# A change to a kernel

A Trainium2 kernel in raw Bass. Each change is traced through the code before it is run; then its result is given, and at the end why.

## The inputs

From the reference program:

~~~python
D_MODEL = 2048
BATCH = 1
SEQ = 512
DEPTH = 1
CHUNK = 64
Q_BLOCK = 128
SB_HEADS = 8
SB_HEAD_DIM = 128
SB_WIDTH = SB_HEADS * SB_HEAD_DIM
SA_HEADS = 8
SA_HEAD_DIM = 128
SA_WIDTH = SA_HEADS * SA_HEAD_DIM
IDX_HEADS = 16
IDX_DIM = 64
TOPK_MAX = 256
RMS_EPS = 1e-6
IN_WIDTH = 4 * SB_WIDTH + 4 * SA_WIDTH + IDX_HEADS * IDX_DIM + IDX_DIM + IDX_HEADS + 2 * D_MODEL
kernel_name = "hybrid_stickbreak_dsa_gated_block"
_drawn_inputs = setup_inputs
def setup_inputs(seed: int = 0) -> dict:
    key = jax.random.key(seed)
    ks = jax.random.split(key, 7)
    x = jax.random.normal(ks[0], (BATCH, SEQ, D_MODEL), jnp.float32)
    norm_gain = 1.0 + 0.01 * jax.random.normal(ks[1], (DEPTH, D_MODEL), jnp.float32)
    w_in = jax.random.normal(ks[2], (DEPTH, D_MODEL, IN_WIDTH), jnp.float32) * D_MODEL ** -0.5
    w_branch_sb = jax.random.normal(ks[3], (DEPTH, SB_WIDTH, D_MODEL), jnp.float32) * SB_WIDTH ** -0.5
    w_branch_sa = jax.random.normal(ks[4], (DEPTH, SA_WIDTH, D_MODEL), jnp.float32) * SA_WIDTH ** -0.5
    w_out = jax.random.normal(ks[5], (DEPTH, D_MODEL, D_MODEL), jnp.float32) * D_MODEL ** -0.5
    final_norm_gain = 1.0 + 0.01 * jax.random.normal(ks[6], (D_MODEL,), jnp.float32)
    return {"x": x, "norm_gain": norm_gain, "w_in": w_in, "w_branch_sb": w_branch_sb,
            "w_branch_sa": w_branch_sa, "w_out": w_out, "final_norm_gain": final_norm_gain}
def setup_inputs(seed=0):
    import zlib
    import numpy as np
    out = dict(_drawn_inputs(seed))
    spreads = {}
    factors = {'norm_gain': 3.462, 'final_norm_gain': 5.574}
    for name, (base, spread) in spreads.items():
        noise = np.random.default_rng([zlib.crc32(name.encode()), seed]).standard_normal(out[name].shape)
        drawn = base * np.exp(spread * noise) if base else spread * noise
        out[name] = __import__('jax').numpy.asarray(drawn.astype(out[name].dtype))
    for name, factor in factors.items():
        out[name] = (out[name] * factor).astype(out[name].dtype)
    return out
~~~

## The kernel

This version passes the check below. Parts that the changes do not touch are left out, as marked.

~~~python
from contextlib import ExitStack
import concourse.bass as bass
from concourse import mybir
D_MODEL, SEQ = 2048, 512
HEADS, HD = 8, 128
IDX_HEADS, IDX_DIM = 16, 64
TOPK = min(256, SEQ // 4)
EPS = 1e-6
P = 128
QT = SEQ // P
KT = D_MODEL // P
CW = 512
# ... lines 13 to 15 left out
BIG = 1e30
# ... lines 17 to 25 left out
WK = [SEQ - P * i for i in range(QT)]
OK = [sum(WK[:i]) for i in range(QT)]
WQ = [P * (i + 1) for i in range(QT)]
OQ = [sum(WQ[:i]) for i in range(QT)]
TRI = sum(WK)
SMALL = 1024
def build(nc, x, norm_gain, w_in, w_branch_sb, w_branch_sa, w_out, final_gain, out):
    F, R, I = mybir.dt.float32, mybir.dt.float32r, mybir.dt.int32
    ALU, ACT, AX = mybir.AluOpType, mybir.ActivationFunctionType, mybir.AxisListType
    ds = bass.ds
    place = {}
    def at(name, shape, dt, offset):
        return nc.alloc_sbuf_tensor_at(name, [P] + shape, dt, offset=offset)
    top = [(nc.sbuf_base + 31) // 32 * 32]
    def region(name, size):
        place[name] = top[0]
        top[0] += size
        return place[name]
    TILE = 4 * SEQ
    region("u_hi", KT * TILE)
    region("u_lo", KT * TILE)
    region("area", 32 * TILE)
    region("stage", 2 * 2 * TILE)
    region("w_hi", RING * 2 * TILE)
    region("w_lo", RING * 2 * TILE)
# ... lines 51 to 57 stand in the diff
    u_lo = at("u_lo", [KT, SEQ], R, place["u_lo"])
    hres = at("hres", [QT, D_MODEL], F, place["u_hi"])
    area = at("area", [32, SEQ], F, place["area"])
    area_r = at("area_r", [32, SEQ], R, place["area"])
    xs = at("xs", [QT, D_MODEL], F, place["area"])
    stage = at("stage", [2, 2, CW], F, place["stage"])
    w_hi = at("w_hi", [RING, 2, CW], R, place["w_hi"])
    w_lo = at("w_lo", [RING, 2, CW], R, place["w_lo"])
    qh, ql, kh, kl, vh, vl = [at(n, [SEQ], R, work + i * TILE)
                              for i, n in enumerate(["qh", "ql", "kh", "kl", "vh", "vl"])]
    x_hi = at("x_hi", [TRI], R, work + 6 * TILE)
# ... lines 69 to 76 stand in the diff
    ixw_lo = at("ixw_lo", [KT, KW], R, work + 6 * TILE + 8 * KT * KW)
    junk = at("junk", [D_MODEL], F, place["u_lo"] + 12 * TILE)
    gain_rows = at("gain_rows", [P], F, place["late"])
    blank = at("blank", [CW], R, place["late"] + 4 * P)
    rstd_row = at("rstd_row", [SEQ], F, place["late"] + 4 * P + 4 * CW)
    rstd_cols = at("rstd_cols", [QT, P], F, work + 14 * TILE)
    kix_hi = at("kix_hi", [SEQ], R, work)
    kix_lo = at("kix_lo", [SEQ], R, work + TILE)
    kw_t = at("kw_t", [SEQ], F, work + 2 * TILE)
    relu = at("relu", [2, SEQ], F, work + 8 * TILE)
    score = at("score", [2, SEQ], F, work + 10 * TILE)
    dist_i = at("dist_i", [TRI], I, work + 3 * TILE)
    o_first = at("o_first", [4, SEQ], F, w2)
    o_in = at("o_in", [8, SEQ], F, work)
    mix = at("mix", [QT, SEQ], F, work + 8 * TILE)
    mix_sa = at("mix_sa", [SEQ], F, work + 12 * TILE)
    fgain = at("fgain", [D_MODEL], F, place["far"])
    junk2 = at("junk2", [2, CW], F, place["far"] + 4 * D_MODEL)
    assert place["far"] + 4 * D_MODEL + 8 * CW <= top[0]
    hg_last = at("hg_last", [QT, CW], F, work + 12 * TILE)
    last_hi = at("last_hi", [KT - 2 * SHARED, CW], R, place["u_lo"])
# ... lines 98 to 108 stand in the diff
        for d in shape:
            size *= d
        small_at[0] += (size + 31) // 32 * 32
        assert small_at[0] <= place["small"] + SMALL
        return at(name, shape, F, small_at[0] - (size + 31) // 32 * 32)
    wix = small("wix", [QT, IDX_HEADS])
    gain = small("gain", [KT])
    top8 = small("top8", [8])
    ss, var, root, rinv, tmp, rstd = [small(n, [QT]) for n in ("ss", "var", "root", "rinv", "tmp", "rstd")]
    nmax, psum_p, pinv = [small(n, [QT]) for n in ("nmax", "psum_p", "pinv")]
    slope = small("slope", [HEADS])
# ... lines 120 to 122 left out
    attn = [nc.alloc_psum_tensor(f"attn{i}", [P, CW], F) for i in range(4)]
    kw_bank = attn[3]
# ... lines 125 to 128 left out
    def turn_bank(k):
        return attn[k] if k < HEAD_START else attn[(k - HEAD_START) % TURN_BANKS]
# ... lines 131 to 145 left out
    def sem(name):
        return nc.alloc_semaphore(name)
    strip_loaded = [sem("strip_loaded0"), sem("strip_loaded1")]
    strip_hi, strip_lo, strip_used = sem("strip_hi"), sem("strip_lo"), sem("strip_used")
    proj_done, proj_free = sem("proj_done"), sem("proj_free")
    x_loaded = [sem(f"x_loaded{p}") for p in range(NS)]
    gain_loaded, ixw_loaded, consts, masks = sem("gain_loaded"), sem("ixw_loaded"), sem("consts"), sem("masks")
    sumsq, norm_step, rooted = sem("sumsq"), sem("norm_step"), sem("rooted")
    cols_ready, cols_turned, row_ready = sem("cols_ready"), sem("cols_turned"), sem("row_ready")
    first_hi, first_lo = sem("first_hi"), sem("first_lo")
    raw_ready, raw_scaled, un_hi_ready, un_lo_ready = (
        sem("raw_ready"), sem("raw_scaled"), sem("un_hi_ready"), sem("un_lo_ready"))
    gain_turned, gain_ready, blank_ready = sem("gain_turned"), sem("gain_ready"), sem("blank_ready")
    xt_done, u_hi_ready, u_lo_ready = sem("xt_done"), sem("u_hi_ready"), sem("u_lo_ready")
    ixw_hi_ready, ixw_lo_ready, kw_done, kw_scaled = sem("ixw_hi_ready"), sem("ixw_lo_ready"), sem("kw_done"), sem("kw_scaled")
    kix_hi_ready, kix_lo_ready = sem("kix_hi_ready"), sem("kix_lo_ready")
    wix_turned, wix_step, wix_ready, dist_ready, far_ready = sem("wix_turned"), sem("wix_step"), sem("wix_ready"), sem("dist_ready"), sem("far_ready")
# ... lines 163 to 171 stand in the diff
    sigmoid_ready = sem("sigmoid_ready")
    o_loaded = [sem(f"o_loaded{i}") for i in range(4)]
    o_first_hi, o_hi, o_lo = sem("o_first_hi"), sem("o_hi"), sem("o_lo")
    branch_sa_done, attn_free, mix_ready, mix_hi, mix_lo = (
        sem("branch_sa_done"), sem("attn_free"), sem("mix_ready"), sem("mix_hi"), sem("mix_lo"))
    res_loaded, fgain_loaded, h_ready, sq_done, y_stored = (
        sem("res_loaded"), sem("fgain_loaded"), sem("h_ready"), sem("sq_done"), sem("y_stored"))
    y_ready = [sem(f"y_ready{i}") for i in range(4)]
    Y_CUTS = (0, 768, 1280, 1536, D_MODEL)
    def y_part(i, part):
        return hg_last[:, i, :] if part == 3 else hres[:, i, Y_CUTS[part]:Y_CUTS[part + 1]]
    early_step, fin_step = sem("early_step"), sem("fin_step")
    hg_ready, last_done = sem("hg_ready"), sem("last_done")
    SCALE = float(HD) ** -0.5
    HALVES = (slice(0, IDX_DIM), slice(IDX_DIM, P))
# ... lines 187 to 193 left out
    SA_LOOPS = ((0, 4), (4, 6), (6, HEADS))
    V_LOOP = 4
    block = nc.Block()
    with block:
        @block.sync
        def _(sp):
# ... lines 200 to 238 left out
            for i in range(QT):
                for part in (0, 1):
                    cols = slice(Y_CUTS[part], Y_CUTS[part + 1])
                    sp.wait_ge(y_ready[part], i + 1)
                    sp.dma_start(out_rows[i][:, cols], hres[:, i, cols]).then_inc(y_stored, 16)
            sp.wait_ge(y_stored, 16 * 4 * QT)
        @block.gpsimd
        def _(pool):
# ... lines 247 to 266 stand in the diff
                pool.dma_start(o_dram[ds(hh, 1)].rearrange("a p s -> p (a s)"), og[:, :]).then_inc(o_stored, 16)
                pool.wait_ge(o_stored, hh * 16 + 16)
                pool.nop(nofuse=True).then_inc(og_free, 1)
            with pool.Fori(0, HEADS) as n:
                store_head(n)
            def outputs_back(j):
# ... lines 273 to 275 left out
            with pool.Fori(HEADS, 2 * HEADS) as hh:
                store_head(hh)
            pool.wait_ge(av_done, 2 * HEADS)
# ... lines 279 to 287 left out
        def _(act):
            A = nc.scalar.activation
            def split_hi(c, s):
# ... lines 291 to 293 left out
                A(w_hi[:, s % RING, :, :], stage[:, s % 2, :, :], ACT.Copy).then_inc(strip_hi, 1)
# ... lines 295 to 301 left out
            def evacuate(c, dst):
                for e in range(4):
                    bank_done(act, c, e)
                    apart()
                    A(dst(e), proj[e][:, :], ACT.Copy).then_inc(proj_free, 1)
            def evacuate_rows(c, dst):
                for i in range(QT):
# ... lines 309 to 311 left out
                    A(d, proj[i][:, :].rearrange("p (h d) -> p h d", h=4), ACT.Copy).then_inc(proj_free, 1)
            def turned_high(k):
                if k < HEAD_START:
                    act.wait_ge(xt_done, k + 1)
                    A(u_hi[:, k, :], turn_bank(k)[:, :], ACT.Copy, scale=gain[:, k:k + 1]).then_inc(u_hi_ready, 1)
                else:
                    act.wait_ge(raw_ready, k + 1)
                    A(by_tile(u_hi[:, k, :]), raw_u(k), ACT.Copy).then_inc(u_hi_ready, 1)
# ... lines 320 to 352 left out
            def in_first(s):
                def f():
# ... lines 355 to 359 left out
                    elif s == 3:
# ... lines 361 to 363 left out
                        A(ixw_hi[:, :, :], ixw[:, :, :], ACT.Copy).then_inc(ixw_hi_ready, 1)
# ... lines 365 to 368 left out
            def in_second(s):
                def f():
                    if s < 6:
                        normal_high(s + 2)
                    if s == 5:
                        act.wait_ge(kw_scaled, 1)
                        for rows_ in HALVES:
                            A(kix_hi[rows_, :], kw_t[0:IDX_DIM, :], ACT.Copy).then_inc(kix_hi_ready, 1)
                    if s == 6:
                        act.wait_ge(dist_ready, QT)
                        A(far[:, :], dist_i[:, :], ACT.Abs).then_inc(far_ready, 1)
                        nc.scalar.preload_act_table_set("natural_log_exp_and_others")
                return f
            for c in range(C_QIX, C_SB):
                chunk(c, [(in_second if c else in_first)(s) for s in range(NS)])
                for e in range(4):
                    bank_done(act, c, e)
                    for par, rows_ in enumerate(HALVES):
                        A(area_r[rows_, 16 + 8 * c + 2 * e + par, :], proj[e][rows_, :],
                          ACT.Copy).then_inc(qix_hi_ready, 1)
            def relu_step(qi, s):
                def f():
                    for h in (2 * s, 2 * s + 1):
# ... lines 392 to 395 left out
                        A(relu[:, n % 2, 0:WQ[qi]], attn[h % 4][:, 0:WQ[qi]], ACT.Relu).then_inc(relu_ready, 1)
# ... lines 397 to 409 left out
            def stage_qk(hh, q_slot, k_slot):
                def f():
                    act.wait_ge(strip_used, hh * NS + (NS * C_SA - NS + 3))
                    apart()
                    A(qh[:, :], area[:, ds(q_slot, 1), :], ACT.Copy, scale=SCALE).then_inc(qk_hi, 1)
                    A(kh[:, :], area[:, ds(k_slot, 1), :], ACT.Copy).then_inc(qk_hi, 1)
                return f
            def v_high(v_slot):
                A(vh[:, :], area[:, ds(v_slot, 1), :], ACT.Copy).then_inc(v_hi, 1)
            def gate_exp_z(hh, z_slot):
                act.wait_ge(og_free, hh + 1)
                apart()
# ... lines 422 to 468 stand in the diff
                    chunk(c, sb_steps(n))
                    act.wait_ge(v_lo, n + 1)
                    act.wait_ge(qk_lo, n * 2 + 2)
                    act.wait_ge(silu_step, n * 3 + 3)
                    if first == V_LOOP:
                        evacuate_rows(c, lambda cols: area[:, ds(n, 4, 8), cols])
                    else:
                        evacuate(c, lambda e: area[:, ds(n + 8 * e, 1), :])
            def sa_steps(n, slot):
                hh = n + HEADS
                def probs(i):
                    act.wait_ge(max_ready, n * 4 + i + 1)
# ... lines 481 to 501 stand in the diff
                    chunk(n + C_GATE, sa_steps(n, lambda kind: b * 8 + a + 2 * kind))
                    act.wait_ge(v_lo, n + HEADS + 1)
                    act.wait_ge(qk_lo, n * 2 + 2 * HEADS + 2)
                    act.wait_ge(silu_step, n * 3 + 3 * HEADS + 3)
                    evacuate(n + C_GATE, lambda e: area[:, ds(b * 8 + a + 2 * e, 1), :])
            def o_high(ts):
                def f():
                    for t in ts:
# ... lines 510 to 513 left out
                        A(u_hi[:, t, :], returned(t), ACT.Copy).then_inc(o_hi, 1)
                return f
            def sigmoid_steps(c):
                def f(e):
                    def g():
                        t = area[:, 8 * (c - C_BRANCH) + 2 * e:8 * (c - C_BRANCH) + 2 * e + 2, :] \
                            if isinstance(c, int) else area[:, ds(c * 8 + (2 * e - 8 * C_BRANCH), 2), :]
                        A(t, t, ACT.Sigmoid).then_inc(sigmoid_ready, 1)
                    return g
                return [f(e) for e in range(4)]
            def mix_high(c):
                for e in range(4):
# ... lines 526 to 528 left out
                    A(area_r[:, ds(d * 2, 1), :], mix[:, e, :], ACT.Copy).then_inc(mix_hi, 1)
# ... lines 530 to 532 left out
            for e in range(4):
                act.wait_ge(mix_ready, e + 1)
                A(area_r[:, 2 * e, :], mix[:, e, :], ACT.Copy).then_inc(mix_hi, 1)
# ... lines 536 to 538 left out
            def squares(c, tiles=range(QT)):
                m = c - C_OUT
                for i in tiles:
# ... lines 542 to 546 left out
                    A(junk2[:, i % 2, :], src, ACT.Square, accum_out=acc).then_inc(sq_done, 1)
# ... lines 548 to 553 left out
            for s in range(SHARED, NS):
                t = 2 * (s - SHARED)
                act.wait_ge(strip_loaded[s % 2], 16 * (C_LAST * NS // 2 + s // 2 + 1))
                A(last_hi[:, t:t + 2, :], stage[:, s % 2, :, :], ACT.Copy).then_inc(strip_hi, 1)
            nc.scalar.preload_act_table_set("sqrt_and_others")
            for i in range(QT):
                squares(C_LAST, (i,))
                act.wait_ge(fin_step, 5 * i + 1)
                A(root[:, i:i + 1], var[:, i:i + 1], ACT.Sqrt).then_inc(rooted, 1)
                act.wait_ge(fin_step, 5 * i + 5)
                act.wait_ge(hg_ready, 4 * (C_LAST - C_OUT) + i + 1)
                for part in (2, 3):
                    t = y_part(i, part)
                    A(t, t, ACT.Copy, scale=rstd[:, i:i + 1]).then_inc(y_ready[part], 1)
                for part in (2, 3):
                    cols = slice(Y_CUTS[part], Y_CUTS[part + 1])
                    act.wait_ge(y_ready[part], i + 1)
                    act.dma_start(out_rows[i][:, cols], y_part(i, part)).then_inc(y_stored, 16)
        @block.vector
        def _(dve):
            V = nc.vector
            def split_lo(c, s):
                dve.wait_ge(strip_hi, c * NS + (s + 1))
                V.tensor_tensor(w_lo[:, s % RING, :, :], stage[:, s % 2, :, :],
                                w_hi[:, s % RING, :, :].bitcast(F), ALU.subtract).then_inc(strip_lo, 1)
# ... lines 579 to 583 left out
            def rsqrt(cols, k, first, between=()):
# ... lines 585 to 590 left out
                step(V.tensor_scalar(v_, s_, 1.0 / D_MODEL, EPS, ALU.mult, ALU.add))
# ... lines 592 to 594 left out
                step(V.tensor_tensor(t_, y_, y_, ALU.mult))
                dve.wait_ge(norm_step, first + 3)
                step(V.tensor_tensor(t_, t_, v_, ALU.mult))
                dve.wait_ge(norm_step, first + 4)
                step(V.tensor_scalar(t_, t_, -0.5, 1.5, ALU.mult, ALU.add))
                dve.wait_ge(norm_step, first + 5)
                step(V.tensor_tensor(rstd[:, cols], y_, t_, ALU.mult))
# ... lines 602 to 611 stand in the diff
                    dve.wait_ge(sumsq, QT)
                V.tensor_scalar(raw_u(k), by_tile(turn_bank(k)[:, :]), gain[:, k:k + 1], None,
                                ALU.mult).then_inc(raw_ready, 1)
            def turned_low(k):
                dve.wait_ge(u_hi_ready, k + 1)
                if k < HEAD_START:
                    V.scalar_tensor_tensor(u_lo[:, k, :], turn_bank(k)[:, :], gain[:, k:k + 1],
                                           u_hi[:, k, :].bitcast(F), ALU.mult, ALU.subtract).then_inc(u_lo_ready, 1)
                    return
                dve.wait_ge(raw_ready, k + 1)
                V.tensor_tensor(by_tile(u_lo[:, k, :]), raw_u(k), by_tile(u_hi[:, k, :].bitcast(F)),
                                ALU.subtract).then_inc(u_lo_ready, 1)
            def scale_raw(p):
                for k in (2 * p, 2 * p + 1):
                    dve.wait_ge(raw_ready, k + 1)
                    V.tensor_tensor(raw_u(k), raw_u(k), by_tile(rstd_row[:, :]), ALU.mult).then_inc(raw_scaled, 1)
            def normal_low(p):
                for k in (2 * p, 2 * p + 1):
                    dve.wait_ge(un_hi_ready, k + 1)
                    V.tensor_tensor(by_tile(u_lo[:, k, :]), raw_u(k), by_tile(u_hi[:, k, :].bitcast(F)),
                                    ALU.subtract).then_inc(un_lo_ready, 1)
            dve.wait_ge(gain_ready, 1)
            turned_low(0)
            dve.wait_ge(first_hi, 1)
            V.tensor_tensor(w_lo[:, 0, 0, :], stage[:, 0, 0, :], w_hi[:, 0, 0, :].bitcast(F),
                            ALU.subtract).then_inc(first_lo, 1)
            turned_low(1)
            dve.wait_ge(strip_hi, 1)
            V.tensor_tensor(w_lo[:, 0, 1, :], stage[:, 0, 1, :], w_hi[:, 0, 1, :].bitcast(F),
                            ALU.subtract).then_inc(strip_lo, 1)
# ... lines 642 to 644 left out
            for k in (2, 3):
                turned_low(k)
            for k in (2, 3):
                turned_raw(k)
            def in_first(s):
                def f():
                    if s + 2 < NS:
                        for k in (2 * s + 4, 2 * s + 5):
                            turned_raw(k)
                        for k in (2 * s + 4, 2 * s + 5):
                            turned_low(k)
                    if s == 3:
                        dve.wait_ge(sumsq, 2 * QT)
                        V.tensor_tensor(ss[:, :], ssq[:, :, 0], ssq[:, :, 1], ALU.add).then_inc(norm_step, 1)
                        dve.wait_ge(norm_step, 1)
# ... lines 660 to 666 stand in the diff
                                        ALU.subtract).then_inc(ixw_lo_ready, 1)
                    elif s == 4:
                        dve.wait_ge(cols_turned, 1)
                        V.tensor_copy(rstd_row[:, :], kw_bank[:, :]).then_inc(row_ready, 1)
                        dve.wait_ge(row_ready, 1)
                    elif s in (5, 6):
# ... lines 673 to 678 left out
            def index_keys_scaled():
                dve.wait_ge(kw_done, 1)
                V.tensor_tensor(kw_t[0:KW, :], kw_bank[0:KW, :], rstd_row[0:KW, :], ALU.mult).then_inc(kw_scaled, 1)
            def index_keys_low():
                dve.wait_ge(kix_hi_ready, 2)
                for rows_ in HALVES:
                    V.tensor_tensor(kix_lo[rows_, :], kw_t[0:IDX_DIM, :], kix_hi[0:IDX_DIM, :].bitcast(F),
                                    ALU.subtract).then_inc(kix_lo_ready, 1)
            def index_weights():
                dve.wait_ge(wix_turned, 1)
                V.tensor_scalar(wix[:, :, :],
                                attn[0][:, 0:QT * KW].rearrange("p (i e) -> p i e", i=QT)[:, :, IDX_DIM:KW],
                                IDX_HEADS ** -0.5 * IDX_DIM ** -0.5, None, ALU.mult).then_inc(wix_step, 1)
                dve.wait_ge(wix_step, 1)
                for i in range(QT):
                    V.tensor_scalar(wix[:, i, 0:IDX_HEADS // 2], wix[:, i, 0:IDX_HEADS // 2], rstd[:, i:i + 1], None,
                                    ALU.mult).then_inc(wix_ready, 1)
# ... lines 696 to 719 left out
            def score_step(qi, s):
                w = WQ[qi]
                acc = score[:, qi % 2, 0:w]
                for h in (2 * s, 2 * s + 1):
                    n = IDX_HEADS * (qi - 1) + h
                    dve.wait_ge(relu_ready, n + 1)
                    if h == 0:
                        if n == 0:
                            dve.wait_ge(wix_ready, QT)
                        V.tensor_scalar(acc, relu[:, n % 2, 0:w], wix[:, qi, h:h + 1], None,
                                        ALU.mult).then_inc(relu_used, 1)
                    else:
                        dve.wait_ge(relu_used, n)
                        V.scalar_tensor_tensor(acc, relu[:, n % 2, 0:w], wix[:, qi, h:h + 1], acc,
                                               ALU.mult, ALU.add).then_inc(relu_used, 1)
# ... lines 735 to 738 left out
            PICK = 2 * ROUNDS + 2
            def pick_round(qi, r):
                w = WQ[qi]
                acc = score[:, qi % 2, 0:w]
                base = PICK * (qi - 1) + 2 * r + 1
                dve.wait_ge(pick_step, base)
                V.max(top8[:, :], acc).then_inc(pick_step, 1)
                dve.wait_ge(pick_step, base + 1)
                V.match_replace(acc, top8[:, :], acc, TAKEN).then_inc(pick_step, 1)
                if r == ROUNDS - 1:
                    dve.wait_ge(pick_step, base + 2)
                    V.tensor_scalar(acc, acc, TAKEN, BIG, ALU.not_equal, ALU.mult).then_inc(pick_step, 1)
                    dve.wait_ge(pick_step, base + 3)
                    t = far[:, OQ[qi]:OQ[qi] + w]
                    V.tensor_tensor(t, t, acc, ALU.add).then_inc(far_ready, 1)
# ... lines 754 to 766 left out
            def qk_low(hh, q_slot, k_slot):
                def f():
                    dve.wait_ge(qk_hi, hh * 2 + 2)
                    V.scalar_tensor_tensor(ql[:, :], area[:, ds(q_slot, 1), :], SCALE, qh[:, :].bitcast(F),
                                           ALU.mult, ALU.subtract).then_inc(qk_lo, 1)
                    V.tensor_tensor(kl[:, :], area[:, ds(k_slot, 1), :], kh[:, :].bitcast(F),
                                    ALU.subtract).then_inc(qk_lo, 1)
                return f
            def v_low(hh, v_slot):
                dve.wait_ge(v_hi, hh + 1)
                V.tensor_tensor(vl[:, :], area[:, ds(v_slot, 1), :], vh[:, :].bitcast(F), ALU.subtract).then_inc(v_lo, 1)
            def silu(hh, z_slot):
                dve.wait_ge(gate_exp, hh + 1)
                V.tensor_scalar(og[:, :], og[:, :], 1.0, None, ALU.add).then_inc(silu_step, 1)
                dve.wait_ge(silu_step, hh * 3 + 1)
                V.reciprocal(og[:, :], og[:, :]).then_inc(silu_step, 1)
                dve.wait_ge(silu_step, hh * 3 + 2)
                V.tensor_tensor(og[:, :], og[:, :], area[:, ds(z_slot, 1), :], ALU.mult).then_inc(silu_step, 1)
            def gated(hh):
                dve.wait_ge(av_done, hh + 1)
# ... lines 787 to 832 stand in the diff
                hh = n + HEADS
                def logits(i):
                    w = WQ[i]
                    t = p_sa[:, OQ[i]:OQ[i] + w]
                    dve.wait_ge(z_done, hh * 4 + i + 1)
                    V.scalar_tensor_tensor(t, far[:, OQ[i]:OQ[i] + w], slope[:, ds(n, 1)], attn[i][:, 0:w],
                                           ALU.mult, ALU.add).then_inc(lg_ready, 1)
                    dve.wait_ge(lg_ready, n * 4 + i + 1)
                    V.tensor_reduce(nmax[:, i:i + 1], t, AX.X, ALU.max, negate=True).then_inc(max_ready, 1)
                def normalize(i):
                    dve.wait_ge(p_exp, n * 4 + i + 1)
                    V.reciprocal(pinv[:, i:i + 1], psum_p[:, i:i + 1]).then_inc(inv_ready, 1)
# ... lines 845 to 854 stand in the diff
                    logits(1)
                def s2():
                    logits(2)
                    logits(3)
                def s3():
                    normalize(0)
                    normalize(1)
                def s4():
# ... lines 863 to 872 stand in the diff
                    n = a * 4 + b
                    chunk(n + C_GATE, sa_steps(n, lambda kind: b * 8 + a + 2 * kind))
            def o_low(ts):
                def f():
                    for t in ts:
                        dve.wait_ge(o_hi, t - 3)
                        V.tensor_tensor(u_lo[:, t, :], returned(t), u_hi[:, t, :].bitcast(F),
                                        ALU.subtract).then_inc(o_lo, 1)
                return f
            def slot_of(c, e, lo):
                if isinstance(c, int):
                    return slice(8 * (c - C_BRANCH) + 2 * e + lo, 8 * (c - C_BRANCH) + 2 * e + lo + 1)
                return ds(c * 8 + (2 * e + lo - 8 * C_BRANCH), 1)
            def mix_sb(c):
                m = c - C_BRANCH
                def f():
                    for e in range(4):
                        bank_done(dve, c, e, strips=NS // 2)
                        dve.wait_ge(sigmoid_ready, m * 4 + e + 1)
                        V.tensor_tensor(mix[:, e, :], proj[e][:, :], area[:, slot_of(c, e, 0), :],
                                        ALU.mult).then_inc(proj_free, 1)
                return f
            def mix_both(c):
                m = c - C_BRANCH
                for e in range(4):
# ... lines 898 to 900 left out
                    V.tensor_tensor(mix_sa[:, :], attn[e][:, :], area[:, slot_of(c, e, 1), :],
                                    ALU.mult).then_inc(attn_free, 1)
# ... lines 903 to 905 left out
                    V.tensor_tensor(mix[:, e, :], mix[:, e, :], mix_sa[:, :], ALU.add).then_inc(mix_ready, 1)
                for e in range(4):
                    dve.wait_ge(mix_hi, m * 4 + e + 1)
                    V.tensor_tensor(area_r[:, slot_of(c, e, 1), :], mix[:, e, :],
                                    area_r[:, slot_of(c, e, 0), :].bitcast(F), ALU.subtract).then_inc(mix_lo, 1)
            dve.wait_ge(o_loaded[0], 16)
            for t in range(4):
# ... lines 913 to 916 left out
                V.tensor_tensor(u_lo[:, t, :], returned(t), u_hi[:, t, :].bitcast(F),
                                ALU.subtract).then_inc(o_lo, 1)
# ... lines 919 to 924 left out
            def residual(c, tiles=range(QT), done=bank_done):
                m = c - C_OUT
                sl = slice(CW * m, CW * m + CW)
                for i in tiles:
                    t = hres[:, i, sl]
                    done(dve, c, i)
                    V.tensor_tensor(t, proj[i][:, :], t, ALU.add).then_inc(h_ready, 1)
# ... lines 932 to 980 left out
        def _(pe):
            def mm3(out_, a_hi, a_lo, b_hi, b_lo, start, stop, free=False):
                nc.tensor.matmul(out_, a_hi, b_hi, start=start, stop=False, skip_group_check=free)
                nc.tensor.matmul(out_, a_hi, b_lo, start=False, stop=False, skip_group_check=free)
                return nc.tensor.matmul(out_, a_lo, b_hi, start=False, stop=stop, skip_group_check=free)
# ... lines 986 to 1087 left out
            def dots(qi, s):
                def f():
                    for h in (2 * s, 2 * s + 1):
# ... lines 1091 to 1098 left out
                        o_ = attn[h % 4][:, 0:WQ[qi]]
                        nc.tensor.matmul(o_, q, kix_lo[:, 0:WQ[qi]], start=True, stop=False)
                        nc.tensor.matmul(o_, q, kix_hi[:, 0:WQ[qi]], start=False, stop=True).then_inc(dots_done, 1)
# ... lines 1102 to 1109 left out
            def times_v(hh):
                pe.wait_ge(v_lo, hh + 1)
                pe.wait_ge(w_low, hh * 4 + 4)
                for i in range(QT):
                    k = slice(OK[i], OK[i] + WK[i])
                    v = slice(P * i, P * i + P)
# ... lines 1116 to 1164 stand in the diff
                    chunk(n + C_GATE, sa_steps(n))
            def branch_chunk(c):
                m_ = c - C_BRANCH
                def sb_free(e):
                    pe.wait_ge(proj_free, c * 4 + (e - 3))
                def sa_free(e):
                    if isinstance(c, int):
                        pe.wait_ge(o_ready, 2 * HEADS)
# ... lines 1173 to 1175 left out
                for s in range(NS):
# ... lines 1177 to 1179 left out
                    else:
                        strip(c, s, s == h, s == NS - 1, banks=attn, free_of=sa_free, done=branch_sa_done,
# ... lines 1182 to 1215 left out
~~~

## The check

Each version is built for the chip and then run in the instruction-level simulator with its race detector on. The run must end, and the outputs must be finite and agree with the reference within bounds. A version can fail by a data race, a semaphore race, a deadlock, NaN or inf, wrong values, a read of memory that it has not written, or a refusal by the build. The simulator fills memory that was never written with NaN and refuses most reads of bytes that still belong to an earlier tile.

## Change 1, to the kernel above

~~~diff
--- before.py
+++ after.py
@@ -51,7 +51,7 @@
     work = region("work", 11 * TILE + 2 * 4 * TRI)
     region("small", SMALL)
     region("far", 4 * TRI)
-    region("const", 5 * 4 * P)
+    region("const", 4 * 4 * P)
     region("late", 5 * 1024)
     assert top[0] <= nc.sbuf_usable_end, top[0]
     u_hi = at("u_hi", [KT, SEQ], R, place["u_hi"])
@@ -69,8 +69,7 @@
     p_sa = at("p_sa", [TRI], F, work + 6 * TILE)
     x_lo = at("x_lo", [TRI], R, work + 6 * TILE + 4 * TRI)
     w2 = work + 6 * TILE + 8 * TRI
-    full = at("full", [2, SEQ], F, w2)
-    eb = at("eb", [2, SEQ], F, w2 + 2 * TILE)
+    eb = at("eb", [QT, SEQ], F, w2)
     og = at("og", [SEQ], F, w2 + 4 * TILE)
     ixw = at("ixw", [KT, KW], F, work + 6 * TILE)
     ixw_hi = at("ixw_hi", [KT, KW], R, work + 6 * TILE + 4 * KT * KW)
@@ -98,11 +97,9 @@
     last_lo = at("last_lo", [KT - 2 * SHARED, CW], R, work)
     far = at("far", [TRI], F, place["far"])
     ident = at("ident", [P], F, place["const"])
-    big_ident = at("big_ident", [P], R, place["const"] + 4 * P)
-    neg_tri = at("neg_tri", [P], R, place["const"] + 8 * P)
-    neg_one = at("neg_one", [P], R, place["const"] + 12 * P)
-    before = at("before", [P], F, place["const"] + 16 * P)
-    cst = at("cst", [2, P], F, w2 + 4 * TILE)
+    hide = at("hide", [P], F, place["const"] + 4 * P)
+    neg_one = at("neg_one", [P], F, place["const"] + 8 * P)
+    before = at("before", [P], F, place["const"] + 12 * P)
     small_at = [place["small"]]
     def small(name, shape):
         size = 4
@@ -163,9 +160,10 @@
     qix_hi_ready = sem("qix_hi_ready")
     dots_done, relu_ready, relu_used, pick_step = sem("dots_done"), sem("relu_ready"), sem("relu_used"), sem("pick_step")
     og_free, qk_hi, qk_lo, v_hi, v_lo = sem("og_free"), sem("qk_hi"), sem("qk_lo"), sem("v_hi"), sem("v_lo")
-    z_done, e_step, e_ready, sp_step, sp_ready = sem("z_done"), sem("e_step"), sem("e_ready"), sem("sp_step"), sem("sp_ready")
-    sp_hi, sp_lo, c_done = sem("sp_hi"), sem("sp_lo"), sem("c_done")
-    w_full, w_low, av_done = sem("w_full"), sem("w_low"), sem("av_done")
+    z_done, z_masked, e_step, e_ready, sp_ready = sem("z_done"), sem("z_masked"), sem("e_step"), sem("e_ready"), sem("sp_ready")
+    hide_ready = sem("hide_ready")
+    sp_summed, lw_ready, w_ready = sem("sp_summed"), sem("lw_ready"), sem("w_ready")
+    w_low, av_done = sem("w_low"), sem("av_done")
     gate_exp, silu_step, o_ready, o_stored = sem("gate_exp"), sem("silu_step"), sem("o_ready"), sem("o_stored")
     lg_ready, max_ready, p_exp, inv_ready, p_ready = sem("lg_ready"), sem("max_ready"), sem("p_exp"), sem("inv_ready"), sem("p_ready")
     pt_done, pt_hi = sem("pt_done"), sem("pt_hi")
@@ -247,20 +245,16 @@
             g = nc.gpsimd
             g.memset(ident[:, :], 0.0).then_inc(consts, 1)
             g.memset(before[:, :], 1.0).then_inc(consts, 1)
-            g.memset(cst[:, 0, :], 0.0).then_inc(consts, 1)
-            g.memset(cst[:, 1, :], -1.0).then_inc(consts, 1)
-            pool.wait_ge(consts, 4)
+            g.memset(neg_one[:, :], -1.0).then_inc(consts, 1)
+            pool.wait_ge(consts, 3)
             g.affine_select(out=ident[:, :], in_=ident[:, :], compare_op=ALU.not_equal, fill=1.0,
                             base=0, pattern=[[-1, P]], channel_multiplier=1).then_inc(masks, 1)
             g.affine_select(out=before[:, :], in_=before[:, :], compare_op=ALU.is_gt, fill=0.0,
-                            base=0, pattern=[[1, P]], channel_multiplier=-1).then_inc(masks, 1)
-            g.affine_select(out=cst[:, 0, :], in_=cst[:, 0, :], compare_op=ALU.is_gt, fill=-1.0,
-                            base=0, pattern=[[1, P]], channel_multiplier=-1).then_inc(masks, 1)
+                            base=0, pattern=[[-1, P]], channel_multiplier=1).then_inc(masks, 1)
             pool.wait_ge(u_lo_ready, KT)
             for i in range(QT):
                 g.iota(dist_i[:, OQ[i]:OQ[i] + WQ[i]], pattern=[[-1, WQ[i]]], base=P * i,
                        channel_multiplier=1).then_inc(dist_ready, 1)
-            pool.wait_ge(consts, 5)
             pool.nop(nofuse=True).then_inc(og_free, 1)
             def store_head(hh):
                 pool.wait_ge(o_ready, hh + 1)
@@ -422,47 +416,35 @@
                 A(og[:, :], area[:, ds(z_slot, 1), :], ACT.Exp, scale=-1.0).then_inc(gate_exp, 1)
             def sb_steps(n):
                 def e_tile(i):
-                    w = WK[i]
-                    act.wait_ge(z_done, n * 4 + i + 1)
-                    if i >= 2:
-                        act.wait_ge(sp_ready, n * 4 + i - 1)
-                    t = eb[:, i % 2, 0:w]
-                    A(t, attn[i][:, 0:w], ACT.Abs).then_inc(e_step, 1)
+                    t = eb[:, i, 0:WQ[i]]
+                    act.wait_ge(z_masked, n * 4 + i + 1)
+                    A(t, attn[i][:, 0:WQ[i]], ACT.Abs).then_inc(e_step, 1)
                     act.wait_ge(e_step, n * 8 + 2 * i + 1)
                     A(t, t, ACT.Exp, scale=-1.0).then_inc(e_step, 1)
                     act.wait_ge(e_step, n * 8 + 2 * i + 2)
                     A(t, t, ACT.Ln, bias=1.0).then_inc(e_ready, 1)
-                def sp_high(i):
-                    act.wait_ge(sp_ready, n * 4 + i + 1)
-                    A(x_hi[:, OK[i]:OK[i] + WK[i]], full[:, i % 2, 0:WK[i]], ACT.Copy).then_inc(sp_hi, 1)
                 def weights(i):
-                    w = WK[i]
-                    if i == 0:
-                        act.wait_ge(c_done, n * 4 + 4)
-                    if i >= 2:
-                        act.wait_ge(w_low, n * 4 + i - 1)
-                    A(full[:, i % 2, 0:w], attn[i][:, 0:w], ACT.Exp).then_inc(w_full, 1)
-                    A(x_hi[:, OK[i]:OK[i] + w], attn[i][:, 0:w], ACT.Exp).then_inc(w_full, 1)
+                    t = p_sa[:, OQ[i]:OQ[i] + WQ[i]]
+                    act.wait_ge(lw_ready, n * 4 + i + 1)
+                    A(t, t, ACT.Exp).then_inc(w_ready, 1)
                 def s1():
                     v_high(n + 2 * HEADS)
                     e_tile(0)
                     e_tile(1)
+                    e_tile(2)
                 def s2():
-                    sp_high(0)
-                    e_tile(2)
-                    sp_high(1)
+                    weights(0)
+                    e_tile(3)
+                    weights(1)
                 def s3():
-                    e_tile(3)
-                    sp_high(2)
-                    sp_high(3)
-                def s5():
-                    weights(0)
-                    weights(1)
-                def s6():
                     weights(2)
                     weights(3)
                 return [stage_qk(n, n, n + HEADS), s1, s2, s3,
-                        lambda: gate_exp_z(n, n + 3 * HEADS), s5, s6]
+                        lambda: gate_exp_z(n, n + 3 * HEADS), lambda: turned_high(n)]
+            def turned_high(hh):
+                act.wait_ge(pt_done, hh * 4 + 4)
+                for i in range(QT):
+                    A(x_hi[:, OK[i]:OK[i] + WK[i]], attn[i][:, 0:WK[i]], ACT.Copy).then_inc(pt_hi, 1)
             for first, end in SA_LOOPS:
                 with act.Fori(first, end) as n:
                     c = n + C_SA
@@ -481,21 +463,14 @@
                     t = p_sa[:, OQ[i]:OQ[i] + WQ[i]]
                     A(t, t, ACT.Exp, bias=nmax[:, i:i + 1],
                       accum_out=psum_p[:, i:i + 1]).then_inc(p_exp, 1)
-                def turned_high(i):
-                    if i == 0:
-                        act.wait_ge(pt_done, n * 4 + 4)
-                    A(x_hi[:, OK[i]:OK[i] + WK[i]], attn[i][:, 0:WK[i]], ACT.Copy).then_inc(pt_hi, 1)
                 def s2():
                     probs(0)
                     probs(1)
                 def s3():
                     probs(2)
                     probs(3)
-                def s5():
-                    for i in range(QT):
-                        turned_high(i)
                 return [stage_qk(hh, slot(0), slot(1)), lambda: v_high(slot(2)), s2, s3,
-                        lambda: gate_exp_z(hh, slot(3)), s5]
+                        lambda: gate_exp_z(hh, slot(3)), lambda: turned_high(hh)]
             with act.Fori(0, 2) as a:
                 with act.Fori(0, 4) as b:
                     n = a * 4 + b
@@ -602,10 +577,8 @@
             V.memset(blank[:, :].bitcast(F), 0.0).then_inc(blank_ready, 1)
             for h in range(HEADS):
                 V.memset(slope[:, h:h + 1], -(2.0 ** (-8.0 * (h + 1) / HEADS)))
-            dve.wait_ge(masks, 3)
-            V.tensor_scalar(big_ident[:, :], ident[:, :], BIG, None, ALU.mult)
-            V.tensor_copy(neg_tri[:, :], cst[:, 0, :])
-            V.tensor_copy(neg_one[:, :], cst[:, 1, :]).then_inc(consts, 1)
+            dve.wait_ge(masks, 2)
+            V.tensor_scalar(hide[:, :], before[:, :], -1.0, BIG, ALU.add, ALU.mult).then_inc(hide_ready, 1)
             def turned_raw(k):
                 dve.wait_ge(xt_done, k + 1)
                 if k == KT // 2:
@@ -660,7 +633,7 @@
                         rsqrt(slice(0, QT), 1, 1)
                         dve.wait_ge(norm_step, 7)
                         for i in range(QT):
-                            V.tensor_scalar(rstd_cols[:, i, :], neg_one[:, :].bitcast(F), rstd[:, i:i + 1], -1.0,
+                            V.tensor_scalar(rstd_cols[:, i, :], neg_one[:, :], rstd[:, i:i + 1], -1.0,
                                             ALU.mult, ALU.mult).then_inc(cols_ready, 1)
                         dve.wait_ge(ixw_hi_ready, 1)
                         V.tensor_tensor(ixw_lo[:, :, :], ixw[:, :, :], ixw_hi[:, :, :].bitcast(F),
@@ -787,46 +760,35 @@
                 dve.wait_ge(silu_step, hh * 3 + 3)
                 V.tensor_tensor(og[:, :], attn[0][:, :], og[:, :], ALU.mult).then_inc(o_ready, 1)
             def sb_steps(n):
-                def softplus(i):
-                    w = WK[i]
+                def mask_z(i):
+                    t = attn[i][:, P * i:P * i + P]
+                    dve.wait_ge(z_done, n * 4 + i + 1)
+                    V.tensor_tensor(t, t, hide[:, :], ALU.add).then_inc(z_masked, 1)
+                def log_weights(i):
+                    w = WQ[i]
+                    t = p_sa[:, OQ[i]:OQ[i] + w]
                     dve.wait_ge(e_ready, n * 4 + i + 1)
-                    if i >= 2:
-                        dve.wait_ge(sp_lo, n * 4 + i - 1)
-                    V.scalar_tensor_tensor(full[:, i % 2, 0:w], attn[i][:, 0:w], 0.0, eb[:, i % 2, 0:w],
-                                           ALU.max, ALU.add).then_inc(sp_step, 1)
-                    dve.wait_ge(sp_step, n * 4 + i + 1)
-                    t = full[:, i % 2, 0:P]
-                    V.tensor_tensor(t, t, before[:, :], ALU.mult).then_inc(sp_ready, 1)
-                def sp_low(i):
-                    w = WK[i]
-                    dve.wait_ge(sp_hi, n * 4 + i + 1)
-                    V.tensor_tensor(x_lo[:, OK[i]:OK[i] + w], full[:, i % 2, 0:w],
-                                    x_hi[:, OK[i]:OK[i] + w].bitcast(F), ALU.subtract).then_inc(sp_lo, 1)
-                def weights_low(i):
-                    w = WK[i]
-                    dve.wait_ge(w_full, n * 8 + 2 * i + 2)
-                    V.tensor_tensor(x_lo[:, OK[i]:OK[i] + w], full[:, i % 2, 0:w],
-                                    x_hi[:, OK[i]:OK[i] + w].bitcast(F), ALU.subtract).then_inc(w_low, 1)
+                    V.scalar_tensor_tensor(t, attn[i][:, 0:w], 0.0, eb[:, i, 0:w],
+                                           ALU.max, ALU.add).then_inc(sp_ready, 1)
+                    dve.wait_ge(sp_ready, n * 4 + i + 1)
+                    V.tensor_tensor_scan(t[:, ::-1], t[:, ::-1], t[:, ::-1], 0.0,
+                                         ALU.add, ALU.max).then_inc(sp_summed, 1)
+                    dve.wait_ge(sp_summed, n * 4 + i + 1)
+                    V.tensor_tensor(t, attn[i][:, 0:w], t, ALU.subtract).then_inc(lw_ready, 1)
                 def s1():
+                    for i in range(QT):
+                        mask_z(i)
                     v_low(n, n + 2 * HEADS)
-                    softplus(0)
-                    softplus(1)
-                def s2():
-                    sp_low(0)
-                    softplus(2)
-                    sp_low(1)
-                def s3():
-                    softplus(3)
-                    sp_low(2)
-                    sp_low(3)
-                def s5():
-                    weights_low(0)
-                    weights_low(1)
-                def s6():
-                    weights_low(2)
-                    weights_low(3)
-                return [qk_low(n, n, n + HEADS), s1, s2, s3,
-                        lambda: silu(n, n + 3 * HEADS), s5, s6, lambda: gated(n)]
+                    log_weights(0)
+                    log_weights(1)
+                return [qk_low(n, n, n + HEADS), s1, lambda: log_weights(2), lambda: log_weights(3),
+                        lambda: silu(n, n + 3 * HEADS), lambda: turned_low(n), None, lambda: gated(n)]
+            def turned_low(hh):
+                for i in range(QT):
+                    dve.wait_ge(pt_hi, hh * 4 + i + 1)
+                    V.tensor_tensor(x_lo[:, OK[i]:OK[i] + WK[i]], attn[i][:, 0:WK[i]],
+                                    x_hi[:, OK[i]:OK[i] + WK[i]].bitcast(F), ALU.subtract).then_inc(w_low, 1)
+            dve.wait_ge(hide_ready, 1)
             with dve.Fori(0, HEADS) as n:
                 chunk(n + C_SA, sb_steps(n))
             def sa_steps(n, slot):
@@ -845,10 +807,6 @@
                     dve.wait_ge(inv_ready, n * 4 + i + 1)
                     t = p_sa[:, OQ[i]:OQ[i] + WQ[i]]
                     V.tensor_scalar(t, t, pinv[:, i:i + 1], None, ALU.mult).then_inc(p_ready, 1)
-                def turned_low(i):
-                    dve.wait_ge(pt_hi, n * 4 + i + 1)
-                    V.tensor_tensor(x_lo[:, OK[i]:OK[i] + WK[i]], attn[i][:, 0:WK[i]],
-                                    x_hi[:, OK[i]:OK[i] + WK[i]].bitcast(F), ALU.subtract).then_inc(w_low, 1)
                 def s1():
                     v_low(hh, slot(2))
                     logits(0)
@@ -863,10 +821,8 @@
                     normalize(2)
                     normalize(3)
                     silu(hh, slot(3))
-                def s5():
-                    for i in range(QT):
-                        turned_low(i)
-                return [qk_low(hh, slot(0), slot(1)), s1, s2, s3, s4, s5, None, lambda: gated(hh)]
+                return [qk_low(hh, slot(0), slot(1)), s1, s2, s3, s4, lambda: turned_low(hh), None,
+                        lambda: gated(hh)]
             dve.wait_ge(far_ready, QT)
             with dve.Fori(0, 2) as a:
                 with dve.Fori(0, 4) as b:
@@ -1116,49 +1072,32 @@
                     m = mm3(attn[0][:, P * i:SEQ], vh[:, v], vl[:, v], x_hi[:, k], x_lo[:, k],
                             i == 0, i == QT - 1)
                 m.then_inc(av_done, 1)
+            def scores(hh):
+                pe.wait_ge(qk_lo, hh * 2 + 2)
+                for i in range(QT):
+                    q = slice(P * i, P * i + P)
+                    mm3(attn[i][:, 0:WQ[i]], qh[:, q], ql[:, q], kh[:, 0:WQ[i]], kl[:, 0:WQ[i]],
+                        True, True).then_inc(z_done, 1)
+            def turn_weights():
+                for i in range(QT):
+                    for q in range(i, QT):
+                        m = nc.tensor.transpose(attn[i][:, P * (q - i):P * (q - i) + P],
+                                                p_sa[:, OQ[q] + P * i:OQ[q] + P * i + P], ident[:, :])
+                    m.then_inc(pt_done, 1)
             def sb_steps(n):
-                def z(i):
-                    k = slice(P * i, P * i + P)
-                    mm3(attn[i][:, 0:WK[i]], kh[:, k], kl[:, k], qh[:, P * i:SEQ], ql[:, P * i:SEQ],
-                        True, True, True).then_inc(z_done, 1)
-                def s0():
-                    pe.wait_ge(qk_lo, n * 2 + 2)
-                    for i in range(QT):
-                        z(i)
                 def s4():
-                    pe.wait_ge(sp_lo, n * 4 + 4)
-                    for i in range(QT):
-                        for j in range(i, QT):
-                            o_ = attn[i][:, P * (j - i):WK[i]]
-                            a = neg_tri if i == j else neg_one
-                            for part in (x_lo, x_hi):
-                                nc.tensor.matmul(o_, a[:, :], part[:, OK[j]:OK[j] + WK[j]],
-                                                 start=False, stop=False, skip_group_check=True)
-                        nc.tensor.matmul(attn[i][:, 0:P], big_ident[:, :], neg_tri[:, :], start=False, stop=True,
-                                         skip_group_check=True).then_inc(c_done, 1)
-                return [s0, None, None, None, s4, None, lambda: times_v(n)]
-            pe.wait_ge(consts, 5)
+                    pe.wait_ge(w_ready, n * 4 + 4)
+                    turn_weights()
+                return [lambda: scores(n), None, None, None, s4, None, lambda: times_v(n)]
             for first, end in SA_LOOPS:
                 with pe.Fori(first, end) as n:
                     chunk(n + C_SA, sb_steps(n), tokens="u" if first == V_LOOP else None)
             def sa_steps(n):
                 hh = n + HEADS
-                def lg(i):
-                    q = slice(P * i, P * i + P)
-                    mm3(attn[i][:, 0:WQ[i]], qh[:, q], ql[:, q], kh[:, 0:WQ[i]], kl[:, 0:WQ[i]],
-                        True, True).then_inc(z_done, 1)
-                def s0():
-                    pe.wait_ge(qk_lo, hh * 2 + 2)
-                    for i in range(QT):
-                        lg(i)
                 def s4():
                     pe.wait_ge(p_ready, n * 4 + 4)
-                    for i in range(QT):
-                        for q in range(i, QT):
-                            m = nc.tensor.transpose(attn[i][:, P * (q - i):P * (q - i) + P],
-                                                    p_sa[:, OQ[q] + P * i:OQ[q] + P * i + P], ident[:, :])
-                        m.then_inc(pt_done, 1)
-                return [s0, None, None, None, s4, None, lambda: times_v(hh)]
+                    turn_weights()
+                return [lambda: scores(hh), None, None, None, s4, None, lambda: times_v(hh)]
             with pe.Fori(0, 2) as a:
                 with pe.Fori(0, 4) as b:
                     n = a * 4 + b
~~~

### Trace

1. The hunks, in order.
 - `const` shrinks from 5 to 4 slots of 512 B.
 - `full[2]` and `eb[2]` become `eb[QT]` at `w2`.
 - `big_ident`, `neg_tri` and `cst` go. `hide` and an F-typed `neg_one` arrive, and `before` moves.
 - Semaphores: `sp_step`, `sp_hi`, `sp_lo`, `c_done`, `w_full` out; `z_masked`, `hide_ready`, `sp_summed`, `lw_ready`, `w_ready` in.
 - Pool: three memsets, two selects, `before` flipped, the `consts` wait of 5 dropped.
 - ACT: `sb_steps` rewritten, `turned_high(hh)` shared by both head kinds.
 - DVE: `hide` built; mask, softplus, scan and subtract; `turned_low(hh)` shared.
 - PE: `scores`, `turn_weights`, no triangular matmuls.

2. Layout. TILE is 2048 B and TRI = 512+384+256+128 = 1280, so 8·TRI = 10240 B = 5 TILE. `w2` = work+11T. `eb[4]` covers 11T to 15T, `og` 15T to 16T, and the region is 16T. `const`: `ident` 0, `hide` 512, `neg_one` 1024, `before` 1536, end 2048. It closes with less space than before.

3. Constants. `consts` receives 3 increments and `pool.wait_ge(consts, 3)` needs all of them. `masks` receives 2 and `dve.wait_ge(masks, 2)` needs both. `neg_one` is a memset before that consts wait, so DVE's `rstd_cols` read is ordered through `masks`. The old `consts` 5 waits on Pool and PE go with the increment that fed them, and `cst`, which overlaid `og`, is gone. PE's early ident wait is left out. `slope` memsets precede the `hide` instruction on the VectorE FIFO, and `dve.wait_ge(hide_ready, 1)` stands before the head loops.

4. Do the masks have the right direction? `pattern=[[-1, P]], channel_multiplier=1` with is_gt keeps 1 where p − f > 0: query p above key f. `hide` = (before − 1)·1e30, which is 0 or −1e30. Old `before` kept f > p with keys on partitions, the same strict mask turned over.

5. Is the arithmetic the same? Masked z is about −1e30: Abs 1e30, Exp(−1e30) = 0, Ln(0+1) = 0, max(z,0)+0 = 0. The reversed scan gives state = max(t + state, t) = t + state because state ≥ 0 and t ≥ 0. That is the inclusive sum over keys ≥ j. Old `cst[:,0]` held −1 where output key m ≤ k, also inclusive, and `neg_one` added later tiles. Then z − sum ≤ 0, so Exp is at most 1, and a masked entry gives Exp(−1e30) = 0. Query 0 gets all zeros, as before. The sums in fp32 carry a small rounding error. No NaN or inf arises.

6. Operands. `mask_z` has one PSUM input and one SBUF input, and writes fp32 to PSUM. The softplus and the subtract also have one PSUM input each. The scan has two SBUF inputs on the same start partition, in place, each element read before its own write. Step −1 is an element step within the partition, and the Trainium skill describes step ±1 in VectorE patterns. Whether slicing accepts `::-1` is builder behaviour; the printed code shows no refusal. It stays a small residue.

7. PSUM order, head n. PE `scores` increments `z_done` to 4n+i+1; DVE masks bank i after it, and PE has moved to bank i+1. ACT's Abs waits for `z_masked` 4n+i+1. DVE's softplus waits for `e_ready`, so ACT has left that bank. PE transposes wait for `w_ready` 4n+4, which needs all four `lw_ready`, so every read of z is over. `turned_high` waits for `pt_done` 4hh+4, and `turned_low(i)` waits for `pt_hi` 4hh+i+1, so bank i is read by one engine at a time. `times_v` waits for `w_low` 4hh+4 before it overwrites bank 0.

8. Counts at n=0, 4, 7. `e_step` adds 8 per head, and e_tile(3) waits at 8n+7 and 8n+8: 7 and 8, 39 and 40, 63 and 64. `sp_ready`, `sp_summed` and `lw_ready` add 4 each in the order 0 to 3. `pt_done` and `pt_hi` reach 32 after head 7, and the first sparse head waits for `pt_done` 8·4+4 = 36 and `pt_hi` 33 to 36. The switch to hh in the shared helpers closes this. `max_ready`, `p_exp` and `p_ready` keep their n base and are raised only there.

9. `p_sa` and `x_hi` both sit at work+6T. Can one destroy the other? DVE and ACT fill `p_sa`, PE transposes it, and ACT writes `x_hi` only after `pt_done` 4hh+4. In the next head `log_weights(0)` writes `p_sa` after `e_ready`, hence after `z_done` of that head. PE issues those matmuls behind `times_v(n)`, and the Trainium skill states that matmuls complete in program order. DVE's `gated` has also waited for `av_done`. The alias is safe. Coverage: transposes read `OQ[q]+P*i` with i ≤ q, inside the written WQ[q], and fill exactly WK[i] columns of bank i.

10. `eb` overlays older data. `score` is 10T to 12T, so `eb[0]` lies on `score[1]`, which DVE used for qi 3. ACT now writes there, where DVE wrote `full` before. ACT's first `eb` write follows `z_masked` 1, raised by a DVE instruction queued after the static pick rounds; VectorE is strict FIFO and a next op starts after the pipe empties. `ixw_lo` (11T to 13.5T) was read by PE long before `z_done` 1. Reuse between heads: ACT writes `eb[i]` of n+1 after its own `lw_ready` 4n+4 wait, which follows every softplus read. `o_first` at `w2` has its load left out; head 7's `eb` use is in any case ahead of its `o_ready`.

11. Deadlock. DVE s1 masks four tiles needing PE s0 only, then waits for `v_hi` and `e_ready` 1 and 2 from ACT s1. ACT s1 needs `z_masked` 1 to 3, raised before those DVE waits. ACT s2 needs `lw_ready` 1 and 2 (DVE s1). DVE s2 needs `e_ready` 3 (ACT s1), DVE s3 needs `e_ready` 4 (ACT s2). ACT s3 needs `lw_ready` 4 from DVE s3, the same-step pattern as the old `sp_high(3)` on `softplus(3)`. PE s4 needs ACT s3; ACT s5 needs PE s4; DVE s5 needs ACT s5; PE s6 needs DVE s5. No cycle appears. The inner order of `chunk` is left out, but old s3 already had mutual same-step waits.

12. Do the new `turned_high(hh)` and `turned_low(hh)` break the earlier functions of those names? They are rebound in the same scope, yet the early calls (`turned_low(0)`, the `in_first` steps) are made before the new `def` executes, while the head lambdas run after it. It closes by Python order. ACT's list of 6 and DVE's of 8 with None match lengths that the sparse heads use.

13. Accumulation groups. `scores` uses start=True and stop=True with the group check on, and each 3-matmul group closes before DVE touches the bank. Dropping the reopened groups removes the need for `skip_group_check`. `times_v` starts with i = 0 over all 512 columns.

14. Weighing. No certain fault stands. The riskiest new access is ACT's `eb[0]` write over `score[1]`, closed by `act.wait_ge(z_masked, n * 4 + i + 1)`. The residue is the builder's handling of `::-1` and left-out waits on changed semaphores. The forecast is a pass.

Verdict before the run: it passes the check (chance of passing: 84 in 100).

### Result

The version passed the check. It also gave the right result on a Trainium2 chip.

## Why change 1 passed

A near version deadlocked:

~~~text
DeadlockException: Deadlock detected!
simulate(): machine quiescent with 12 timeline(s) still parked — deadlock:
  The program has branches, so an instruction said to be still to come may never run.
  Core 0: DVE is stuck at I-2387 (TensorScalarPtr, kernel.py:581): masks (Sem118) is 2 and must be >= 3. Everything found on this core that adds to it has run; PL I-456 (TensorScalarAffineSelect, kernel.py:252) is the last in program order.
  Core 0: SP is stuck at I-123 (DMACopy, kernel.py:204): strip_lo (Sem103) is 0 and must be >= 1. DVE I-2396 (TensorTensor, kernel.py:613) would add 1, but comes 5 instructions after I-2387, where DVE is stuck; 119 more instructions would add to it.
[cut]
~~~

From that version to this one:

~~~diff
--- before.py
+++ after.py
@@ -578,5 +578,5 @@
             for h in range(HEADS):
                 V.memset(slope[:, h:h + 1], -(2.0 ** (-8.0 * (h + 1) / HEADS)))
-            dve.wait_ge(masks, 3)
+            dve.wait_ge(masks, 2)
             V.tensor_scalar(hide[:, :], before[:, :], -1.0, BIG, ALU.add, ALU.mult).then_inc(hide_ready, 1)
             def turned_raw(k):
~~~

The easiest place to break was the number of Pool mask increments. The change deletes the select on `cst[:, 0, :]`, so only the `ident` and `before` selects still carry `.then_inc(masks, 1)`. `masks` can therefore never exceed 2. The line that keeps it right is `dve.wait_ge(masks, 2)`.

The near version differs only there, with `dve.wait_ge(masks, 3)`. Its message shows DVE held at I-2387 with "masks (Sem118) is 2 and must be >= 3", and everything that adds to it had run, PL I-456 being the last. I-2387 is a TensorScalarPtr, which fits the write of `hide`. SP then waits for `strip_lo`, whose first increment, I-2396, comes 5 instructions later on the stuck DVE queue.

The rule comes from the code and the message: a wait may ask for no more than the remaining increments can give. At 2, both selects are finished, so `before` is complete when `hide` is computed. `neg_one` is ordered too, because `pool.wait_ge(consts, 3)` stands between the three memsets and the selects. The `consts` waits for 5 on Pool and PE went together with their increments.

The trace in hindsight. The forecast was right, and step 3 decided it: it counted 2 `masks` increments against the wait for 2.

Step 10 is false in "a next op starts after the pipe empties", used as a completion guarantee. The Trainium skill says that a next op that is not held starts earlier, and that the DRAIN is no data-visibility fence.

Step 10 also rested on left-out lines, among them the placement of the pick rounds, the value of `KW` behind "11T to 13.5T", and the load of `o_first`. Step 11 rested on the unseen order inside `chunk`. The result settles for these inputs that `::-1` builds and that the checker finds no race or deadlock. The chip run gave the right result, but does not by itself prove that overlay ordered.

To carry over. When a change deletes a setup instruction that increments a shared semaphore, recount the remaining increments and check every wait on that semaphore, on all engines, against the new total.
